# A change to a kernel

A Trainium2 kernel in raw Bass. Each change is traced through the code before it is run; then its result is given, and at the end why.

## The inputs

From the reference program:

~~~python
D_MODEL = 1024
BATCH = 1
SEQ = 256
DEPTH = 2
N_A_LAYERS = DEPTH // 2
N_B_LAYERS = DEPTH - N_A_LAYERS
CHUNK = 128
A_EXPAND = 2
A_WIDTH = A_EXPAND * D_MODEL
A_GROUPS = 16
A_GROUP_DIM = A_WIDTH // A_GROUPS
HEAD_DIM = 64
N_Q_HEADS = D_MODEL // HEAD_DIM
N_KV_HEADS = max(1, N_Q_HEADS // 8)
Q_PER_KV = N_Q_HEADS // N_KV_HEADS
B_WIDTH = N_Q_HEADS * HEAD_DIM
KV_WIDTH = N_KV_HEADS * HEAD_DIM
WINDOW = 128
ROPE_THETA = 10000.0
EPS = 1e-5
DEPTH_2 = 1
N_HEADS_NA = 8
N_HEADS_DIL = 8
D_NA = N_HEADS_NA * HEAD_DIM
D_DIL = N_HEADS_DIL * HEAD_DIM
D_MIX = D_NA + D_DIL
GRID_W = 64
NA_ROWS_MAX = 8
NA_COLS = 16
DIL_CONFIGS = ((128, 1), (512, 4), (2048, 16))
Q_BLOCK = 128
PEER_HEADS = 8
PEER_NKEYS = 128
PEER_N = PEER_NKEYS * PEER_NKEYS
PEER_DKEY = 256
PEER_TOPK = 16
PEER_TOKEN_BLOCK = 128
EPS_2 = 1e-6
_drawn_inputs = setup_inputs
def setup_inputs(seed=0):
    out = dict(first_inputs(seed))
    for name, value in second_inputs(seed + 1).items():
        if name != "x":
            out[name + "_2"] = value
    return out
def setup_inputs(seed=0):
    import zlib
    import numpy as np
    out = dict(_drawn_inputs(seed))
    spreads = {}
    factors = {'a_norm_g': 2.884,
     'a_ln_g': 7.664,
     'a_ln_b': 7.675,
     'a_bs': 3.901,
     'kv_norm_g': 5.844,
     'b_kv': 2.689,
     'b_norm_g': 5.599,
     'b_bq': 6.683,
     'b_sinks': 2.951,
     'norm1_g_2': 3.843,
     'na_rpb_2': 2.723,
     'out_norm_na_g_2': 60.495,
     'out_norm_dil_g_2': 57.524,
     'final_g_2': 22.632,
     'norm2_g_2': 15.012}
    for name, (base, spread) in spreads.items():
        noise = np.random.default_rng([zlib.crc32(name.encode()), seed]).standard_normal(out[name].shape)
        drawn = base * np.exp(spread * noise) if base else spread * noise
        out[name] = __import__('jax').numpy.asarray(drawn.astype(out[name].dtype))
    for name, factor in factors.items():
        out[name] = (out[name] * factor).astype(out[name].dtype)
    return out
~~~

## The kernel

This version passes the check below. Parts that the changes do not touch are left out, as marked.

~~~python
from contextlib import ExitStack
import numpy as np
import concourse.bass as bass
from concourse import mybir
F32 = mybir.dt.float32
F32R = mybir.dt.float32r
U32 = mybir.dt.uint32
ALU = mybir.AluOpType
ACT = mybir.ActivationFunctionType
AX_X = mybir.AxisListType.X
P = 128
T = 256
NT = T // P
D = 1024
KC = D // P
CW = KC * P
AW = 2048
AG = AW // P
HD = 64
NPAIR = 8
NMOD = 6 * D // P
NK = 128
PH = 8
TOPK = 16
# ... lines 25 to 27 left out
RING = 4
C_V, C_UG = 0, AG
C_AOUT = C_UG + 2 * AG
C_KV = C_AOUT + 2 * KC
C_QG = C_KV + 2
C_BOUT = C_QG + 2 * NPAIR
C_V2 = C_BOUT + KC
# ... lines 35 to 41 stand in the diff
LATE = NK - EARLY
NCHUNK = C_UV + 2 * LATE
assert C_WQ % RING == 2 and EARLY % RING == 0 and C_UV % RING == 2
V_AG, V_KG, V_BG, V_BQ, V_BK, V_N1, V_N2 = 0, 8, 16, 24, 32, 33, 41
V_ADAB, V_OG = 49, 49 + NMOD
V_FG = V_OG + 8
NVEC = V_FG + 8
ROWS = [TOPK // (a + 1) for a in range(TOPK)]
STARTS = [sum(ROWS[:a]) for a in range(TOPK)]
NCAND = sum(ROWS)
class Chain:
    def __init__(self, eng, sem):
        self.eng, self.sem, self.n = eng, sem, 0
    def mark(self, ins):
        self.n += 1
        ins.then_inc(self.sem, 1)
        return self.n
    def after(self, n):
        self.eng.wait_ge(self.sem, n)
    def __call__(self, ins):
        self.after(self.mark(ins))
def up(c, g=None, per=1):
    return c if g is None else g * per + c
def tiles(view, c, g=None, per=1, width=1):
    if g is None:
        return view[:, c:c + width]
    n = view.shape[1] // per * per
    grouped = view[:, 0:n].rearrange("p (g j) n -> p g j n", j=per)
    return grouped[:, bass.ds(g + c // per, 1), c % per:c % per + width].rearrange("p a j n -> p (a j) n")
def column(view, c, g=None, per=1):
    if g is None:
        return view[:, c:c + 1]
    n = view.shape[1] // per * per
    return view[:, 0:n].rearrange("p (g j) -> p g j", j=per)[:, bass.ds(g + c // per, 1), c % per]
def two_block_kernel(nc, stream, xT, vecs, cI, cB, rows, wsT, adaT, att_bias, skT, spill, out):
    with ExitStack() as ctx:
        def sb(name, shape, dt=F32):
            return ctx.enter_context(nc.sbuf_tensor(name, shape, dt))
        def sem(name):
            return ctx.enter_context(nc.semaphore(name))
        raw = sb("raw", [P, RING, CW])
        WH = sb("WH", [P, RING, CW], F32R)
        WL = sb("WL", [P, RING, CW], F32R)
        X1H = sb("X1H", [P, KC, T], F32R)
        X1L = sb("X1L", [P, KC, T], F32R)
        idio = sb("idio", [P, 2 * P])
        ident, iota = idio[:, 0:P], idio[:, P:2 * P]
        ones = sb("ones", [P, P])
        vec = sb("vec", [P, NVEC])
        small = sb("small", [P, 168])
        tmp = [sb(f"tmp{i}", [P, T]) for i in range(6)]
# ... lines 93 to 108 stand in the diff
            return nc.alloc_sbuf_tensor_at(name, shape, dt, offset=base + off)
        x = at("x", 0, [P, KC, T])
        uR = at("uR", 8, [P, 2, T])
        X2H = at("X2H", 8, [P, KC, T], F32R)
        X2L = at("X2L", 16, [P, KC, T], F32R)
# ... lines 114 to 143 left out
        on = at("on", 95, [P, NT, P])
        t3 = at("t3", 96, [P, 2, T])
        gr2 = at("gr2", 98, [P, 2, T])
        th = at("th", 100, [P, 2, T])
        F = at("F", 68, [P, KC, T])
# ... lines 149 to 155 stand in the diff
        i16 = at("i16", 74, [P, NT, 2 * PH, TOPK])
        cand = at("cand", 76, [P, NT * PH, NCAND])
        cid = at("cid", 79.5, [P, NT * PH, NCAND])
        best = at("best", 83, [P, NT * PH, TOPK])
        pos = at("pos", 84, [P, NT * PH, TOPK], U32)
        posf = at("posf", 85, [P, NT * PH, TOPK])
        sid = at("sid", 86, [P, NT * PH, TOPK])
        i1 = at("i1", 87, [P, NT * PH, TOPK])
        i2 = at("i2", 88, [P, NT * PH, TOPK])
        sk = at("sk", 99, [P, 2, NK])
        sc2 = at("sc2", 90, [P, NT, NK])
        ix8 = at("ix8", 91, [P, NT, TOPK], U32)
        g2b = at("g2b", 92, [P, D])
        diags = at("diags", 100, [P, KC, P])
        zsum = at("zsum", 91.5, [P, NT * PH])
        posi = at("posi", 104, [P, NT * PH, TOPK], U32)
# ... lines 172 to 187 left out
        ps = ctx.enter_context(nc.psum_tensor("ps", [P, 8, 512], F32))
        raw_in = [sem(f"raw_in{i}") for i in range(RING)]
        h_done, l_done, chunk_done = sem("h_done"), sem("l_done"), sem("chunk_done")
        x_in, c_in, a_in, b_in, sk_in = sem("x_in"), sem("c_in"), sem("a_in"), sem("b_in"), sem("sk_in")
        ada_in = [sem(f"ada_in{i}") for i in range(2)]
        bias_in = [sem(f"bias_in{i}") for i in range(2)]
        ada_used = sem("ada_used")
        dve_link, act_link = sem("dve_link"), sem("act_link")
        sum_ready, psn_ready, m_ready, root_ready, r_ready = (
            sem("sum_ready"), sem("psn_ready"), sem("m_ready"), sem("root_ready"), sem("r_ready"))
        rt_ready, rtok_ready = sem("rt_ready"), sem("rtok_ready")
        ones_ready, cb_ready = sem("ones_ready"), sem("cb_ready")
        sq_ready, sacc_done, x_ready = sem("sq_ready"), sem("sacc_done"), sem("x_ready")
        xg_ready, xh_ready, xl_ready = sem("xg_ready"), sem("xh_ready"), sem("xl_ready")
        yf_ready, yh_ready, yl_ready = sem("yf_ready"), sem("yh_ready"), sem("yl_ready")
        v_out, st_done = sem("v_out"), sem("st_done")
        ln_m, ln_root, xhat_ready = sem("ln_m"), sem("ln_root"), sem("xhat_ready")
        ws_ready, vs_ready, sv_mm = sem("ws_ready"), sem("vs_ready"), sem("sv_mm")
        ur_ready, th_ready = sem("ur_ready"), sem("th_ready")
        gr_ready, sg_ready, svb_ready = sem("gr_ready"), sem("sg_ready"), sem("svb_ready")
        k_ready, v_ready = sem("k_ready"), sem("v_ready")
        qb_ready, rope_mm, rope_s, rope_c, q_ready = (
            sem("qb_ready"), sem("rope_mm"), sem("rope_s"), sem("rope_c"), sem("q_ready"))
        s_mm, s_ready, mx_ready, negm_ready, dsk_ready = (
            sem("s_mm"), sem("s_ready"), sem("mx_ready"), sem("negm_ready"), sem("dsk_ready"))
        p_ready, es_ready, den_ready, rc_ready = sem("p_ready"), sem("es_ready"), sem("den_ready"), sem("rc_ready")
        pt_mm, pt_ready, o_mm, on_ready, ot_mm, ot_done = (
            sem("pt_mm"), sem("pt_ready"), sem("o_mm"), sem("on_ready"), sem("ot_mm"), sem("ot_done"))
        gate_ready = sem("gate_ready")
        qt_ready, sc_mm, sc_ready, sc_used = sem("qt_ready"), sem("sc_mm"), sem("sc_ready"), sem("sc_used")
        tr_mm, spill_done = sem("tr_mm"), sem("spill_done")
# ... lines 219 to 225 stand in the diff
            sem("gelu_ready"), sem("w_ready"), sem("wh_ready"), sem("wl_ready"))
        fin_in, fy_ready, fsum_ready, out_ready, out_done = (
            sem("fin_in"), sem("fy_ready"), sem("fsum_ready"), sem("out_ready"), sem("out_done"))
        ada_sum, ln_r, t_ready, mxs_ready, mt_ready = (
            sem("ada_sum"), sem("ln_r"), sem("t_ready"), sem("mxs_ready"), sem("mt_ready"))
        vg_ready, mg_ready, acc_clear, diag_ready = (
            sem("vg_ready"), sem("mg_ready"), sem("acc_clear"), sem("diag_ready"))
        block = ctx.enter_context(nc.Block())
        @block.sync
        def _(sp):
            def load(c, g=None, group=None, j=0):
                if g is not None or c >= RING:
                    sp.wait_ge(l_done, up(c - RING + 1, g, RING))
                slot = c % RING
                if g is None:
                    sp.dma_start(raw[:, slot, :], stream[c]).then_inc(raw_in[slot], 16)
                else:
                    sp.dma_start(raw[:, slot:slot + 1, :], group[j][:, bass.ds(g, 1), :]).then_inc(raw_in[slot], 16)
# ... lines 244 to 261 left out
            for k, loads in enumerate(later):
                for j in range(RING):
                    load(RING * (k + 1) + j)
                    if j == 1:
                        for dst, src, done in loads:
                            sp.dma_start(dst, src).then_inc(done, 16)
            first = len(later) + 1
            rounds = NCHUNK // RING
            cs = groups(RING * first, rounds - first)
            with sp.Fori(0, rounds - first) as g:
                for j in range(RING):
                    load(RING * first + j, g, cs, j)
            for c in range(RING * rounds, NCHUNK):
                load(c)
            sp.wait_ge(w_ready, LATE)
# ... lines 277 to 283 left out
            sp.wait_ge(out_done, 16 * NT)
        def fours(eng, n, step):
            for j in range(4):
                step(j)
# ... lines 288 to 305 stand in the diff
            ada_pairs = adaT.rearrange("(g j) p n -> j p g n", j=2)
            bias_pairs = att_bias.rearrange("(g j) p n -> j p g n", j=2)
            def load_ada(n, g=None):
                act.wait_ge(ada_used, up(n - 1, g, 2))
                src = adaT[n:n + 1].rearrange("a p n -> p a n") if g is None else ada_pairs[n % 2][:, bass.ds(g + n // 2, 1), :]
                act.dma_start(ada[:, n % 2:n % 2 + 1, :], src).then_inc(ada_in[n % 2], 16)
            def load_bias(m, g=None):
                act.wait_ge(s_ready, up(8 + m - 1, g, 2))
                src = att_bias[m:m + 1].rearrange("a p n -> p a n") if g is None else bias_pairs[m % 2][:, bass.ds(g + m // 2, 1), :]
                act.dma_start(bias[:, m % 2:m % 2 + 1, :], src).then_inc(bias_in[m % 2], 16)
            def hi(c, g=None):
                slot = c % RING
                act.wait_ge(raw_in[slot], up((c // RING + 1) * 16, g, 16))
                if g is not None or c >= RING:
                    act.wait_ge(chunk_done, up(c - RING + 1, g, RING))
                act.activation(WH[:, slot, :], raw[:, slot, :], ACT.Copy).then_inc(h_done, 1)
# ... lines 322 to 326 left out
            for kc in range(KC):
                act.wait_ge(xg_ready, kc + 1)
                act.activation(X1H[:, kc, :], xg0[:, kc, :], ACT.Copy).then_inc(xh_ready, 1)
# ... lines 330 to 334 left out
            def v_step(q, g=None):
                if g is not None or q >= 1:
                    hi(2 * q + 3, g)
                act.wait_ge(chunk_done, up(2 * q + 2, g, 4))
# ... lines 339 to 355 left out
            act.activation(small[:, 166:167], vec[:, 0:1], ACT.Silu).then_inc(act_link, 1)
            def y_high(n, g=None):
                act.wait_ge(yf_ready, up(n + 1, g, 2))
                act.activation(tiles(YH, n, g, 2), tmp[4 + n % 2][:, :].unsqueeze(1), ACT.Copy).then_inc(yh_ready, 1)
# ... lines 360 to 373 left out
            def sq_gained(n, g=None):
                act.wait_ge(x_ready, up(8 + n + 1, g, 4))
                act.wait_ge(sacc_done, up(8 + 2 * n - 1, g, 8))
                act.activation(tmp[4][:, :].unsqueeze(1), tiles(x, n, g, 4), ACT.Square).then_inc(sq_ready, 1)
                act.wait_ge(sacc_done, up(8 + 2 * n, g, 8))
                act.activation(tmp[3][:, :].unsqueeze(1), tiles(x, n, g, 4), ACT.Square,
                               scale=column(vec[:, V_FG:V_FG + 8], n, g, 4)).then_inc(sq_ready, 1)
            def sq_tile(k, src, ready, value, n, g, per):
# ... lines 382 to 384 left out
                act.activation(tmp[4][:, :].unsqueeze(1), tiles(src, n, g, per), ACT.Square).then_inc(sq_ready, 1)
            def aout_after(n, g=None):
                for i, XH in enumerate((X1H, X2H)):
                    act.wait_ge(xg_ready, up(KC + 2 * n + i + 1, g, 4))
                    act.activation(tiles(XH, n, g, 2), tmp[2 * i + n % 2][:, :].unsqueeze(1),
                                   ACT.Copy).then_inc(xh_ready, 1)
# ... lines 391 to 418 left out
            def pt_out(p, g):
# ... lines 420 to 422 left out
                for h in range(2):
                    act.activation(pT[:, h, :, :].rearrange("p k t -> p (k t)"), ps[:, 6 + h, :],
                                   ACT.Copy).then_inc(pt_ready, 1)
            def swa_step(m, g=None):
# ... lines 427 to 429 left out
                if g is not None or m >= 3:
                    act.wait_ge(yf_ready, up(AG + m - 2, g, 2))
                    act.activation(tiles(YH, m - 3, g, 2), tmp[4 + (m + 1) % 2][:, :].unsqueeze(1),
                                   ACT.Copy).then_inc(yh_ready, 1)
# ... lines 434 to 464 left out
            def x1_high(n0):
                for kc in range(KC):
                    act.wait_ge(xg_ready, n0 + kc + 1)
                    act.activation(X1H[:, kc, :], F[:, kc, :], ACT.Copy).then_inc(xh_ready, 1)
# ... lines 469 to 473 left out
            def v2_step(q, g):
                hi(C_V2 + 2 * q + 3, g)
                act.wait_ge(chunk_done, up(C_V2 + 2 * q + 2, g, 4))
                for t in range(NT):
                    act.activation(tiles(vC[:, t, :].rearrange("p (q n) -> p q n", n=T), q, g, 2),
                                   ps[:, q % 2 * 2 + t:q % 2 * 2 + t + 1, 0:T], ACT.Copy).then_inc(v_out, 1)
# ... lines 480 to 483 left out
            def mix_step(m, g=None):
                if m < 8:
                    hi(C_QK + 2 * m + 3, g)
                    act.wait_ge(chunk_done, up(C_QK + 2 * m + 1, g, 4))
                    act.wait_ge(s_mm, up(8 + m - 1, g, 2))
                    act.activation(qs[:, m % 2, :], ps[:, m % 2, 0:T], ACT.Copy).then_inc(qt_ready, 1)
# ... lines 490 to 501 left out
            def norm_high(k):
                for n in range(4 * k, 4 * k + 4):
                    act.wait_ge(yf_ready, AG + 8 + n + 1)
                    act.activation(YH[:, n, :], FY[:, n, :], ACT.Copy).then_inc(yh_ready, 1)
# ... lines 506 to 511 left out
            def cout_step(n, g=None):
                hi(C_COUT + 3 + n, g)
# ... lines 514 to 517 left out
            with act.Fori(1, 2) as g:
# ... lines 519 to 524 left out
            act.wait_ge(act_link, 1)
            link.n = 1
            for i in range(4):
                link(act.activation(xtok[:, i // 2, i % 2 * 512:i % 2 * 512 + 512], ps[:, 4 + i, :], ACT.Copy))
            act.dma_start(spill[:, 0:NT * D], xtok[:, :, :].rearrange("p t n -> p (t n)")).then_inc(spill_done, 16)
            act.wait_ge(tr_mm, 2)
# ... lines 531 to 547 stand in the diff
                for n in range(4):
                    wq_step(n, g)
# ... lines 550 to 585 stand in the diff
                act.wait_ge(chunk_done, C_UV + 1 if g is None and i == 0 else up(C_UV + 2 * i, g, 4))
                if g is not None or i >= 2:
                    act.wait_ge(wl_ready, up(EARLY + i - 1, g, 2))
                act.activation(tmp[i % 2][:, :], ps[:, i % 2, 0:T], ACT.Gelu).then_inc(gelu_ready, 1)
            def w_high(i, g=None):
                act.wait_ge(w_ready, up(i + 1, g, 2))
                act.wait_ge(chunk_done, up(C_UV + 2 * i - 1, g, 4))
                act.activation(wvH[:, i % 2, :], tmp[2 + i % 2][:, :], ACT.Copy).then_inc(wh_ready, 1)
            hi(C_UV + 3)
            gelu(0)
            w_high(0)
            hi(C_UV + 4)
            hi(C_UV + 5)
            def column_step(i, g=None):
                gelu(i, g)
                w_high(i, g)
                hi(C_UV + 4 + 2 * i, g)
# ... lines 603 to 618 left out
        def _(dve):
            link = Chain(dve, dve_link)
            def lo(c, g=None):
                slot = c % RING
                dve.wait_ge(h_done, up(c + 1, g, RING))
                if g is not None or c >= RING:
                    dve.wait_ge(chunk_done, up(c - RING + 1, g, RING))
                dve.tensor_tensor(WL[:, slot, :], raw[:, slot, :], WH[:, slot, :].bitcast(F32),
                                  ALU.subtract).then_inc(l_done, 1)
            def ada_tile(n, g=None):
# ... lines 629 to 634 left out
                dve.tensor_copy(column(modT, n, g, 2), st2).then_inc(ada_used, 1)
# ... lines 636 to 658 left out
            for kc in range(KC):
                dve.wait_ge(xh_ready, kc + 1)
                dve.tensor_tensor(X1L[:, kc, :], xg0[:, kc, :], X1H[:, kc, :].bitcast(F32),
                                  ALU.subtract).then_inc(xl_ready, 1)
# ... lines 663 to 666 left out
            def v_step(q, g=None):
# ... lines 668 to 673 left out
                for t in range(NT):
                    dve.wait_ge(v_out, up(2 * q + t + 1, g, 4))
                    dve.bn_stats(tiles(vst[:, t, :, :], q, g, 2),
                                 tiles(V[:, t, :].rearrange("p (q n) -> p q n", n=T), q, g, 2)).then_inc(st_done, 1)
# ... lines 678 to 690 left out
            for t in range(NT):
                dve.tensor_scalar(V[:, t, :], V[:, t, :], mv[:, 2 * t:2 * t + 1], rstd[:, t:t + 1],
                                  ALU.subtract, ALU.mult).then_inc(xhat_ready, 1)
            def y_low(n, count, src, g, per):
                dve.wait_ge(yh_ready, up(count + 1, g, per))
                dve.tensor_tensor(tiles(YL, n, g, per), src, tiles(YH, n, g, per).bitcast(F32),
                                  ALU.subtract).then_inc(yl_ready, 1)
            def ug_step(n, g=None):
                lo(C_UG + 3 + 2 * n, g)
                dve.wait_ge(chunk_done, up(C_UG + 1 + 2 * n, g, 4))
# ... lines 701 to 704 left out
                dve.wait_ge(chunk_done, up(C_UG + 2 + 2 * n, g, 4))
                dve.tensor_tensor(tmp[n % 2][:, :], ps[:, 2 + n % 2, 0:T], R[:, 0, :], ALU.mult).then_inc(gr_ready, 1)
                dve.wait_ge(sv_mm, up(n + 1, g, 2))
                dve.tensor_tensor(tmp[2 + n % 2][:, :].rearrange("p (c t) -> p c t", c=NT),
                                  ps[:, 4 + n % 2, 0:T].rearrange("p (c t) -> p c t", c=NT),
                                  tiles(bsb, n, g, 2).broadcast_to([P, NT, P]), ALU.add).then_inc(svb_ready, 1)
# ... lines 711 to 719 left out
            def x_low(XL, XH, n, count, src, g, per, cper):
                dve.wait_ge(xh_ready, up(count + 1, g, cper))
                dve.tensor_tensor(tiles(XL, n, g, per), src, tiles(XH, n, g, per).bitcast(F32),
                                  ALU.subtract).then_inc(xl_ready, 1)
# ... lines 724 to 726 left out
            def aout_step(n, g=None):
                lo(C_AOUT + 3 + 2 * n, g)
                lo(C_AOUT + 4 + 2 * n, g)
                dve.wait_ge(chunk_done, up(C_AOUT + 2 + 2 * n, g, 4))
# ... lines 731 to 734 left out
                for i, gain in enumerate((V_KG, V_BG)):
                    dve.tensor_scalar(tmp[2 * i + n % 2][:, :].unsqueeze(1), tiles(x, n, g, 2),
                                      column(vec[:, gain:gain + 8], n, g, 2), None, ALU.mult).then_inc(xg_ready, 1)
# ... lines 738 to 763 left out
            dve.wait_ge(chunk_done, C_KV + 1)
# ... lines 765 to 769 left out
            dve.wait_ge(chunk_done, C_KV + 2)
# ... lines 771 to 774 left out
            def soft_in(p, g, sinks):
# ... lines 776 to 785 left out
                ins = dve.scalar_tensor_tensor(out=s[:, :, :].rearrange("p (h t) k -> p h (t k)", h=2),
                                               in0=ps[:, 4:6, :], scalar=HD ** -0.5, in1=b,
                                               op0=ALU.mult, op1=ALU.add)
                ins.then_inc(s_ready, 1)
# ... lines 790 to 792 left out
                if sinks:
                    sink = tiles(sinkb, p, g, 2)
                    dve.tensor_tensor(mx.unsqueeze(1), mx.unsqueeze(1), sink, ALU.max).then_inc(mxs_ready, 1)
# ... lines 796 to 798 left out
                if sinks:
                    dve.tensor_tensor(dsk.unsqueeze(1), negm.unsqueeze(1), sink, ALU.add).then_inc(dsk_ready, 1)
# ... lines 801 to 818 left out
            def swa_step(m, g=None):
# ... lines 820 to 828 left out
                if m < 8:
                    dve.wait_ge(chunk_done, up(C_QG + 1 + 2 * m, g, 4))
# ... lines 831 to 843 left out
                if m < 8:
                    dve.wait_ge(chunk_done, up(C_QG + 2 + 2 * m, g, 4))
# ... lines 846 to 861 left out
            def bout_step(n, g):
                lo(C_BOUT + 3 + n, g)
                dve.wait_ge(chunk_done, up(C_BOUT + n + 1, g, 4))
# ... lines 865 to 877 left out
            def modulated(k, gains, shifts):
# ... lines 879 to 886 left out
                for kc in range(KC):
                    dve.wait_ge(xh_ready, (3 + k) * KC + kc + 1)
                    dve.tensor_tensor(X1L[:, kc, :], F[:, kc, :], X1H[:, kc, :].bitcast(F32),
                                      ALU.subtract).then_inc(xl_ready, 1)
# ... lines 891 to 897 left out
            def mix_step(m, g=None):
                if m < 8:
                    lo(C_QK + 2 * m + 3, g)
                if g is not None or m >= 3:
                    dve.wait_ge(ot_mm, up(8 + m - 2, g, 2))
                    dve.tensor_copy(tiles(oT, m - 3, g, 2), ps[:, 2 + m % 2:3 + m % 2, T:2 * T]).then_inc(ot_done, 1)
# ... lines 904 to 907 left out
                if m < 8:
                    lo(C_QK + 2 * m + 4, g)
                    dve.wait_ge(chunk_done, up(C_QK + 2 * m + 2, g, 4))
# ... lines 911 to 936 left out
            def cout_step(n, g):
                lo(C_COUT + 3 + n, g)
                dve.wait_ge(chunk_done, up(C_COUT + n + 1, g, 4))
# ... lines 940 to 946 left out
            dve.tensor_tensor(diags[:, :, :], ident.unsqueeze(1).broadcast_to([P, KC, P]),
                              mod[:, 40:48].unsqueeze(2).broadcast_to([P, KC, P]), ALU.mult).then_inc(diag_ready, 1)
            rms(6, D, EPS_B, ps[:, 7, 0:T])
            modulated(1, s2, mod[:, 24:32])
            def top16(rows, firsts, bests, places):
# ... lines 952 to 958 left out
                    link.after(replaced)
                    d.append(link.mark(dve.max(b[:, 8:16], rest)))
                for rest, b, place, second in zip(firsts, bests, places, d):
                    link.after(second)
# ... lines 963 to 969 stand in the diff
                link.after(last)
                dve.tensor_copy(i16[:, :, n, :], ix8[:, :, :]).then_inc(sc_used, 1)
            dve.wait_ge(sc_used, 2 * PH)
            vr = v16[:, :, :, :].rearrange("p t (h q) k -> p (t h) q k", q=2)
            ir = i16[:, :, :, :].rearrange("p t (h q) k -> p (t h) q k", q=2)
            steps_ = [(a, a + 1, ROWS[a], STARTS[a]) for a in range(8)] + [(8, TOPK, 1, STARTS[8])]
            R16 = NT * PH
            for a, b, n, at0 in steps_:
# ... lines 978 to 985 left out
                link.mark(dve.scalar_tensor_tensor(out=cid[:, :, at0:at0 + w], in0=ia, scalar=float(NK), in1=ib,
# ... lines 987 to 994 left out
            dve.tensor_tensor(best[:, :, :], best[:, :, :], zsum[:, :].unsqueeze(2).broadcast_to([P, R16, TOPK]),
                              ALU.subtract).then_inc(exp_in, 1)
            link(dve.tensor_copy(posf[:, :, :], pos[:, :, :]))
            link(dve.tensor_tensor(eq[:, :, :, :].rearrange("p r k c -> p (r k) c"),
                                   posf[:, :, :].rearrange("p r k -> p (r k)").unsqueeze(2)
                                   .broadcast_to([P, R16 * TOPK, NCAND]),
                                   iota[:, 0:NCAND].unsqueeze(1).broadcast_to([P, R16 * TOPK, NCAND]), ALU.is_equal))
            link(dve.tensor_tensor(eq[:, :, :, :], eq[:, :, :, :],
                                   cid[:, :, :].unsqueeze(2).broadcast_to([P, R16, TOPK, NCAND]), ALU.mult))
            link(dve.tensor_reduce(sid[:, :, :], eq[:, :, :, :], AX_X, ALU.add))
            link(dve.tensor_copy(pos[:, :, :], sid[:, :, :]))
            link(dve.tensor_scalar(posi[:, :, :], pos[:, :, :], 7, None, ALU.logical_shift_right))
            link(dve.tensor_scalar(pos[:, :, :], pos[:, :, :], NK - 1, None, ALU.bitwise_and))
            link(dve.tensor_copy(i1[:, :, :], posi[:, :, :]))
            link(dve.tensor_copy(i2[:, :, :], pos[:, :, :]))
            dve.wait_ge(exp_ready, 1)
            link(dve.tensor_reduce(zsum[:, :], best[:, :, :], AX_X, ALU.add))
            link(dve.reciprocal(zsum[:, :], zsum[:, :]))
# ... lines 1013 to 1048 stand in the diff
            def gated(i, g=None):
# ... lines 1050 to 1059 stand in the diff
                dve.tensor_tensor(wvL[:, i % 2, :], tmp[2 + i % 2][:, :], wvH[:, i % 2, :].bitcast(F32),
                                  ALU.subtract).then_inc(wl_ready, 1)
            lo(C_UV + 3)
            gated(0)
            w_low(0)
            lo(C_UV + 4)
            lo(C_UV + 5)
            def column_step(i, g=None):
                gated(i, g)
                w_low(i, g)
                lo(C_UV + 4 + 2 * i, g)
                lo(C_UV + 5 + 2 * i, g)
            column_step(1)
            column_step(2)
            with dve.Fori(1, (LATE - 4) // 2) as g:
# ... lines 1075 to 1081 left out
            dve.wait_ge(chunk_done, NCHUNK)
# ... lines 1083 to 1097 left out
        def _(pool):
# ... lines 1099 to 1103 left out
            def v_affine(n, g=None):
                if g is not None or n >= 2:
                    pool.wait_ge(sv_mm, up(n - 1, g, 2))
                src = Vg[:, n] if g is None else \
# ... lines 1108 to 1168 left out
            with pool.Fori(0, KC) as g:
# ... lines 1170 to 1175 left out
            with pool.Fori(0, 4) as g:
                add_square(24, tmp[5][:, :], g)
            clear(qb[:, 0, :], 5)
            with pool.Fori(0, 4) as g:
                add_square(28, qb[:, 0, :], g)
            pool.wait_ge(psn_ready, 6)
# ... lines 1182 to 1201 stand in the diff
            pe.wait_ge(c_in, 32)
            def product(out_ap, stat, mov, k0=0, first=True, last=True):
                sH, sL, mH, mL = (*stat, *mov)
                for kc in range(KC):
                    for i, (a, b) in enumerate(((sH, mH), (sH, mL), (sL, mH))):
# ... lines 1207 to 1209 left out
            def weight(W, slot, n=1):
                if n == 1:
                    return lambda kc: W[:, slot, kc * P:(kc + 1) * P]
                return lambda kc: W[:, slot:slot + n, kc * P:(kc + 1) * P]
            def acts(X, k0=0):
                return lambda kc: X[:, k0 + kc, :]
            def feature_tile(c, g, bank, XH, XL, k0=0, first=True, last=True):
                pe.wait_ge(l_done, up(c + 1, g, RING))
                mm = product(ps[:, bank, 0:T], (weight(WH, c % RING), weight(WL, c % RING)),
                             (acts(XH, k0), acts(XL, k0)), first=first, last=last)
                mm.then_inc(chunk_done, 1)
            def token_tiles(c, g, bank, XH, XL, n):
                pe.wait_ge(l_done, up(c + n, g, RING))
# ... lines 1223 to 1230 left out
                mm.then_inc(chunk_done, n)
# ... lines 1232 to 1378 left out
            def mix_step(m, g=None):
                if m < 8:
                    pe.wait_ge(v_out, 24) if g is None and m < 2 else pe.wait_ge(qt_ready, up(m - 1, g, 2))
                    feature_tile(C_QK + 2 * m, g, m % 2, X1H, X1L)
                if 1 <= m <= 8:
                    p = m - 1
                    pe.wait_ge(qt_ready, up(p + 1, g, 2))
# ... lines 1386 to 1417 left out
            pe.wait_ge(diag_ready, 1)
            for i in range(2):
                mm = pe.matmul(ps[:, 2 + i, :], ones[:, :],
                               diags[:, 4 * i:4 * i + 4, :].rearrange("p k n -> p (k n)"), start=True, stop=True)
# ... lines 1422 to 1439 stand in the diff
                for n in range(4):
                    wq_step(n, g)
# ... lines 1442 to 1466 stand in the diff
                slot = c % RING
                for t in range(NT):
                    ts_ = slice(t * P, (t + 1) * P)
                    for h in range(2):
                        hs = slice(h * 512, (h + 1) * 512)
                        for i, (a, b) in enumerate(((wvH, WH), (wvH, WL), (wvL, WH))):
                            mm = pe.matmul(ps[:, 4 + 2 * t + h, :], a[:, j % 2, ts_], b[:, slot, hs],
                                           start=(first and i == 0), stop=(last and i == 2),
                                           skip_group_check=True)
                mm.then_inc(chunk_done, 1)
            def up_tile(i, c, g=None):
# ... lines 1478 to 1486 stand in the diff
            with pe.Fori(0, (LATE - 2) // 2) as g:
                for i in (1, 2):
                    up_tile(i + 1, C_UV + 1 + 2 * i, g)
                    down(EARLY + i, C_UV + 2 + 2 * i, g)
            down(NK - 1, NCHUNK - 1, last=True)
def _constants():
    ident = np.eye(P, dtype=np.float32)
    iota = np.tile(np.arange(P, dtype=np.float32), (P, 1))
    half = HD // 2
    perm = np.zeros((P, P), np.float32)
    for f in range(P):
        if f % HD < half:
            perm[f + half, f] = -1.0
        else:
            perm[f - half, f] = 1.0
# ... lines 1502 to 1510 left out
    for span, step in ((128, 1), (512, 4), (2048, 16)):
# ... lines 1512 to 1581 left out
~~~

## The check

Each version is built for the chip and then run in the instruction-level simulator with its race detector on. The run must end, and the outputs must be finite and agree with the reference within bounds. A version can fail by a data race, a semaphore race, a deadlock, NaN or inf, wrong values, a read of memory that it has not written, or a refusal by the build. The simulator fills memory that was never written with NaN and refuses most reads of bytes that still belong to an earlier tile.

## Change 1, to the kernel above

~~~diff
--- before.py
+++ after.py
@@ -35,7 +35,8 @@
 C_QK = C_V2 + KC
 C_COUT = C_QK + 2 * NPAIR
 C_WQ = C_COUT + KC
-EARLY = 20
+TOP = 20
+EARLY = TOP + T // 8
 C_U = C_WQ + 2 * PH
 C_V1 = C_U + EARLY
 C_UV = C_V1 + EARLY
@@ -93,16 +94,15 @@
         base_wv = nc.sbuf_base
         wvH = sb("wvH", [P, 2, T], F32R)
         wvL = sb("wvL", [P, 2, T], F32R)
+        hot_more = sb("hot_more", [P, 6 * NK])
         base = nc.sbuf_base
-        W = sb("W", [P, EARLY, T])
-        G = sb("G", [P, T, LATE])
-        assert nc.lookup_mloc(W).addr == base and nc.lookup_mloc(wvH).addr == base_wv
+        A = sb("A", [P, NK, T])
+        assert nc.lookup_mloc(A).addr == base and nc.lookup_mloc(wvH).addr == base_wv
         base_hot = nc.lookup_mloc(tmp[3]).addr
-        free_slot = (C_V1 + 3) % RING * CW * 4
-        O1 = nc.alloc_sbuf_tensor_at("O1", [P, 8, NK], F32, offset=nc.lookup_mloc(WH).addr + free_slot)
-        O2 = [nc.alloc_sbuf_tensor_at("O2a", [P, 2, 4, NK], F32, offset=base_hot),
-              nc.alloc_sbuf_tensor_at("O2b", [P, 2, 4, NK], F32, offset=nc.lookup_mloc(WL).addr + free_slot)]
-        assert base_hot + 8 * NK * 4 <= base
+        O1 = nc.alloc_sbuf_tensor_at("O1", [P, 8, NK], F32, offset=base_hot)
+        O2a = nc.alloc_sbuf_tensor_at("O2a", [P, 4, NK], F32, offset=base_hot + 8 * NK * 4)
+        O2b = nc.alloc_sbuf_tensor_at("O2b", [P, 2, 4, NK], F32, offset=base_hot + 12 * NK * 4)
+        assert base_hot + 20 * NK * 4 <= base
         def at(name, kib, shape, dt=F32):
             off = int(kib * 1024)
             assert off + int(np.prod(shape[1:])) * 4 <= T * NK * 4, name
@@ -149,7 +149,7 @@
         FY = at("FY", 76, [P, KC, T])
         bias = at("bias", 100, [P, 2, 4 * T])
         vC = at("vC", 108, [P, NT, D])
-        eq = at("eq", EARLY, [P, NT * PH, TOPK, NCAND])
+        eq = at("eq", TOP, [P, NT * PH, TOPK, NCAND])
         qt = at("qt", 68, [P, 2, T])
         sc = at("sc", 70, [P, 2, NT, NK])
         v16 = at("v16", 72, [P, NT, 2 * PH, TOPK])
@@ -219,7 +219,7 @@
         lists_ready, lt_mm, lt_ready, exp_in, exp_ready = (
             sem("lists_ready"), sem("lt_mm"), sem("lt_ready"), sem("exp_in"), sem("exp_ready"))
         hot2_ready = [sem(f"hot2_ready{i}") for i in range(2)]
-        gm_ready = sem("gm_ready")
+        gm_ready, prod_ready = sem("gm_ready"), sem("prod_ready")
         dist_ready, dist2_ready = sem("dist_ready"), sem("dist2_ready")
         hot_ready, gate_mm, gate_out = sem("hot_ready"), sem("gate_mm"), sem("gate_out")
         gelu_ready, w_ready, wh_ready, wl_ready = (
@@ -288,18 +288,14 @@
             with eng.Fori(1, n // 4) as g:
                 for j in range(4):
                     step(j, g)
-        def hot2_in(e, half, g=None):
-            i2s = tmp[2][:, :].rearrange("p (g j) -> p g j", j=4)
-            k = 2 * e + half
-            i2s = i2s[:, k] if g is None else \
-                i2s.rearrange("p (g k) j -> p k g j", k=4)[:, k, bass.ds(g, 1), :].rearrange("p a j -> p (a j)")
+        def hot2_in(e, half):
+            i2s = tmp[2][:, 8 * e + 4 * half:8 * e + 4 * half + 4]
             return iota.unsqueeze(1).broadcast_to([P, 4, NK]), i2s.unsqueeze(2).broadcast_to([P, 4, NK])
-        def rounds(eng, step):
-            step(0)
-            step(1)
-            with eng.Fori(1, T // 16) as g:
-                step(0, g)
-                step(1, g)
+        def in_place(e):
+            return TOP + max(0, e - 1)
+        def gate_bank(e):
+            return 4 + 2 * (e % 2)
+        ROUNDS = T // 8
         @block.scalar
         def _(act):
             link = Chain(act, act_link)
@@ -531,17 +527,22 @@
             for i in range(2):
                 link(act.activation(g2b[:, i * 512:i * 512 + 512], ps[:, 2 + i, :], ACT.Copy))
             act.dma_start(spill[:, NT * D:NT * D + D], g2b[:, :]).then_inc(spill_done, 16)
-            def wq_step(n, g=None):
-                hi(C_WQ + 3 + n, g)
+            def qt_out(n, g=None):
                 act.wait_ge(chunk_done, up(C_WQ + 1 + n, g, 4))
                 if g is not None or n >= 2:
                     act.wait_ge(sc_mm, up(n - 1, g, 4))
                 act.activation(qt[:, n % 2, :], ps[:, n % 2, 0:T], ACT.Copy).then_inc(qt_ready, 1)
+            def sc_out(n, g=None):
                 act.wait_ge(sc_mm, up(n + 1, g, 4))
                 if g is not None or n >= 2:
                     act.wait_ge(sc_used, up(n - 1, g, 4))
                 act.activation(sc[:, n % 2, :, :].rearrange("p t n -> p (t n)"), ps[:, 2 + n % 2, 0:T],
                                ACT.Copy).then_inc(sc_ready, 1)
+            def wq_step(n, g=None):
+                hi(C_WQ + 3 + n, g)
+                qt_out(n, g)
+                if g is not None or n >= 1:
+                    sc_out(n - 1, g)
             for n in range(4):
                 wq_step(n)
             with act.Fori(1, 4) as g:
@@ -550,36 +551,51 @@
             def early_step(j, g=None):
                 hi(C_U + 3 + j, g)
                 act.wait_ge(chunk_done, up(C_U + j + 1, g, 4))
-                act.activation(tiles(W, j, g, 4), ps[:, j % 2:j % 2 + 1, 0:T], ACT.Gelu).then_inc(gelu_ready, 1)
-            fours(act, EARLY, early_step)
+                act.activation(tiles(A, j, g, 4), ps[:, j % 2:j % 2 + 1, 0:T], ACT.Gelu).then_inc(gelu_ready, 1)
+                if g is None and j == 0:
+                    sc_out(2 * PH - 1)
+            fours(act, TOP, early_step)
             act.wait_ge(exp_in, 1)
             act.activation(best[:, :, :], best[:, :, :], ACT.Exp).then_inc(exp_ready, 1)
             act.wait_ge(lt_mm, 1)
             for i in range(3):
                 act.activation(tmp[i][:, :], ps[:, 4 + i, 0:T], ACT.Copy).then_inc(lt_ready, 1)
             act.wait_ge(spill_done, 32)
-            def eight_step(e, g=None):
-                o = O2[1][:, e, :, :].rearrange("p k n -> p (k n)")
-                act.wait_ge(dist_ready, up(e + 1, g, 2))
+            def hot_second(e):
+                o = O2b[:, e % 2, :, :].rearrange("p k n -> p (k n)")
+                act.wait_ge(dist_ready, e + 1)
                 act.activation(o, o, ACT.Square).then_inc(dist2_ready, 1)
-                act.wait_ge(dist2_ready, up(e + 1, g, 2))
+                act.wait_ge(dist2_ready, e + 1)
                 act.activation(o, o, ACT.Relu, bias=ones[:, 0:1], scale=-1.0).then_inc(hot2_ready[1], 1)
-                if g is not None or e >= 1:
-                    gates_out(e - 1, g)
-            def gates_out(e, g=None):
-                for n in range(2):
-                    act.wait_ge(gate_mm, up(8 * e + 4 * n + 4, g, 16))
-                    late = tiles(G[:, :, :].rearrange("p (q t) n -> p q (t n)", t=4), 2 * e + n, g, 4)
-                    act.activation(late.rearrange("p a (t n) -> p (a t) n", t=4),
-                                   ps[:, 2 * (e % 2) + n, :].rearrange("p (t n) -> p t n", t=4)[:, :, EARLY:NK],
-                                   ACT.Copy).then_inc(gate_out, 1)
-            rounds(act, eight_step)
-            gates_out(T // 8 - 1)
-            act.wait_ge(gm_ready, T // 8)
+            def gates_out(e):
+                act.wait_ge(gate_mm, 8 * e + 8)
+                src = ps[:, gate_bank(e):gate_bank(e) + 2, :].rearrange("p b (t n) -> p (b t) n", t=4)
+                act.activation(A[:, in_place(e):NK, 8 * e:8 * e + 8].rearrange("p j t -> p t j"),
+                               src[:, :, in_place(e):NK], ACT.Copy).then_inc(gate_out, 1)
+            def gelu_round(m):
+                j, n = TOP + m, min(T, 8 * (m + 2))
+                act.wait_ge(chunk_done, C_U + j + 1)
+                if m >= 2:
+                    act.wait_ge(prod_ready, m - 1)
+                ins = act.activation(ps[:, 2 + j % 2, 0:n], ps[:, j % 2, 0:n], ACT.Gelu)
+                if n < T:
+                    ins = act.activation(A[:, j, n:T], ps[:, j % 2, n:T], ACT.Gelu)
+                ins.then_inc(gelu_ready, 1)
+            hot_second(0)
+            for e in range(ROUNDS):
+                if e >= 1:
+                    gelu_round(e - 1)
+                hi(C_U + TOP + 3 + e)
+                if e + 1 < ROUNDS:
+                    hot_second(e + 1)
+                gates_out(e)
+            gelu_round(ROUNDS - 1)
+            act.wait_ge(gm_ready, ROUNDS)
+            act.wait_ge(prod_ready, ROUNDS)
             def early_down(j, g=None):
                 if g is not None or j >= 2:
                     act.wait_ge(chunk_done, up(C_V1 + j - 1, g, 4))
-                act.activation(wvH[:, j % 2:j % 2 + 1, :], tiles(W, j, g, 4), ACT.Copy).then_inc(wh_ready, 1)
+                act.activation(wvH[:, j % 2:j % 2 + 1, :], tiles(A, j, g, 4), ACT.Copy).then_inc(wh_ready, 1)
                 hi(C_V1 + 3 + j, g)
             fours(act, EARLY, early_down)
             def gelu(i, g=None):
@@ -963,7 +979,6 @@
                     last = link.mark(dve.max_index(place[:, 8:16], b[:, 8:16], rest))
                 return last
             for n in range(2 * PH):
-                lo(C_WQ + 3 + n)
                 dve.wait_ge(sc_ready, n + 1)
                 last = top16([sc[:, n % 2, t, :] for t in range(NT)], [sc2[:, t, :] for t in range(NT)],
                              [v16[:, t, n, :] for t in range(NT)], [ix8[:, t, :] for t in range(NT)])
@@ -1013,36 +1028,42 @@
             dve.tensor_tensor(best[:, :, :], best[:, :, :], zsum[:, :].unsqueeze(2).broadcast_to([P, R16, TOPK]),
                               ALU.mult).then_inc(lists_ready, 1)
             dve.wait_ge(lt_ready, 3)
-            dve.wait_ge(gelu_ready, EARLY)
-            by_eights = W[:, :, :].rearrange("p j (e t) -> p e t j", t=8)
-            def early_gated(e, g=None):
-                dve.wait_ge(gate_out, up(2 * e + 2, g, 4))
-                if g is None:
-                    w8 = by_eights[:, e]
-                else:
-                    w8 = by_eights.rearrange("p (g k) t j -> p k g t j", k=2)[:, e % 2, bass.ds(g + e // 2, 1)]\
-                        .rearrange("p a t j -> p (a t) j")
-                gates = ps[:, 2 * (e % 2):2 * (e % 2) + 2, :].rearrange("p b (t n) -> p (b t) n", t=4)[:, :, 0:EARLY]
-                dve.tensor_tensor(w8, w8, gates, ALU.mult).then_inc(gm_ready, 1)
-            def eight_step(e, g=None):
-                if g is not None or e >= 2:
-                    early_gated(e - 2, g)
-                    dve.wait_ge(gate_mm, up(8 * e - 12, g, 16))
-                dve.tensor_tensor(O2[0][:, e, :, :], *hot2_in(e, 0, g), ALU.is_equal).then_inc(hot2_ready[0], 1)
+            def gated_round(e):
+                dve.wait_ge(gate_out, e + 1)
+                dve.wait_ge(gelu_ready, in_place(e))
+                gates = ps[:, gate_bank(e):gate_bank(e) + 2, :].rearrange("p b (t n) -> p (b t) n", t=4)
+                done = A[:, 0:in_place(e), 8 * e:8 * e + 8].rearrange("p j t -> p t j")
+                dve.tensor_tensor(done, done, gates[:, :, 0:in_place(e)], ALU.mult).then_inc(gm_ready, 1)
+            def product_round(m):
+                j, n = TOP + m, min(T, 8 * (m + 2))
+                dve.wait_ge(gelu_ready, j + 1)
+                dve.wait_ge(gate_out, min(ROUNDS, m + 2))
+                dve.tensor_tensor(A[:, j, 0:n], A[:, j, 0:n], ps[:, 2 + j % 2, 0:n], ALU.mult).then_inc(prod_ready, 1)
+            for e in range(ROUNDS):
+                if e >= 1:
+                    dve.wait_ge(gate_mm, 8 * e - 4)
+                dve.tensor_tensor(O2a[:, :, :], *hot2_in(e, 0), ALU.is_equal).then_inc(hot2_ready[0], 1)
                 for n in range(8):
-                    if g is not None or e >= 1:
-                        dve.wait_ge(gate_mm, up(8 * e + n - 7, g, 16))
-                    dve.tensor_scalar(O1[:, n, :], iota, column(tmp[1], 8 * e + n, g, 16),
-                                      column(tmp[0], 8 * e + n, g, 16), ALU.is_equal, ALU.mult).then_inc(hot_ready, 1)
-            rounds(dve, eight_step)
-            early_gated(T // 8 - 2)
-            early_gated(T // 8 - 1)
-            dve.wait_ge(gm_ready, T // 8)
+                    if e >= 1:
+                        dve.wait_ge(gate_mm, 8 * e + n - 7)
+                    t = 8 * e + n
+                    dve.tensor_scalar(O1[:, n, :], iota, tmp[1][:, t:t + 1], tmp[0][:, t:t + 1],
+                                      ALU.is_equal, ALU.mult).then_inc(hot_ready, 1)
+                if e >= 1:
+                    gated_round(e - 1)
+                if e >= 2:
+                    product_round(e - 2)
+            gated_round(ROUNDS - 1)
+            product_round(ROUNDS - 2)
+            product_round(ROUNDS - 1)
+            dve.wait_ge(gm_ready, ROUNDS)
+            dve.wait_ge(prod_ready, ROUNDS)
+            dve.wait_ge(l_done, C_V1 + 3)
             def early_down(j, g=None):
                 dve.wait_ge(wh_ready, up(j + 1, g, 4))
                 if g is not None or j >= 2:
                     dve.wait_ge(chunk_done, up(C_V1 + j - 1, g, 4))
-                dve.tensor_tensor(wvL[:, j % 2:j % 2 + 1, :], tiles(W, j, g, 4),
+                dve.tensor_tensor(wvL[:, j % 2:j % 2 + 1, :], tiles(A, j, g, 4),
                                   wvH[:, j % 2:j % 2 + 1, :].bitcast(F32), ALU.subtract).then_inc(wl_ready, 1)
                 lo(C_V1 + 3 + j, g)
             fours(dve, EARLY, early_down)
@@ -1050,10 +1071,8 @@
                 dve.wait_ge(gelu_ready, up(EARLY + i + 1, g, 2))
                 if g is not None or i >= 2:
                     dve.wait_ge(wl_ready, up(EARLY + i - 1, g, 2))
-                gi = G[:, :, i:i + 1] if g is None else \
-                    G[:, :, 1:LATE - 1].rearrange("p t (g j) -> p j t g", j=2)[:, i - 1, :, bass.ds(g, 1)]
-                dve.tensor_tensor(tmp[2 + i % 2][:, :].unsqueeze(2), tmp[i % 2][:, :].unsqueeze(2), gi,
-                                  ALU.mult).then_inc(w_ready, 1)
+                dve.tensor_tensor(tmp[2 + i % 2][:, :].unsqueeze(1), tmp[i % 2][:, :].unsqueeze(1),
+                                  tiles(A, EARLY + i, g, 2), ALU.mult).then_inc(w_ready, 1)
             def w_low(i, g=None):
                 dve.wait_ge(wh_ready, up(EARLY + i + 1, g, 2))
                 dve.wait_ge(chunk_done, up(C_UV + 2 * i - 1, g, 4))
@@ -1182,20 +1201,24 @@
             clear(tmp[5][:, :], 6)
             with pool.Fori(0, KC) as g:
                 add_square(32, tmp[5][:, :], g)
-            pool.wait_ge(l_done, C_U + 3)
-            def early_low(j, g=None):
-                c = C_U + 3 + j
+            pool.wait_ge(l_done, C_WQ + 3)
+            def pool_low(c, g=None):
                 slot = c % RING
                 pool.wait_ge(h_done, up(c + 1, g, RING))
                 pool.tensor_tensor(WL[:, slot, :], raw[:, slot, :], WH[:, slot, :].bitcast(F32),
                                    ALU.subtract).then_inc(l_done, 1)
-            fours(pool, EARLY, early_low)
+            fours(pool, 2 * PH + TOP, lambda n, g=None: pool_low(C_WQ + 3 + n, g))
             pool.wait_ge(lt_ready, 3)
-            def eight_step(e, g=None):
-                if g is not None:
-                    pool.wait_ge(gate_mm, up(8 * e - 8, g, 16))
-                pool.tensor_tensor(O2[1][:, e, :, :], *hot2_in(e, 1, g), ALU.subtract).then_inc(dist_ready, 1)
-            rounds(pool, eight_step)
+            def distance(e):
+                if e >= 2:
+                    pool.wait_ge(gate_mm, 8 * e - 8)
+                pool.tensor_tensor(O2b[:, e % 2, :, :], *hot2_in(e, 1), ALU.subtract).then_inc(dist_ready, 1)
+            distance(0)
+            distance(1)
+            for e in range(ROUNDS):
+                pool_low(C_U + TOP + 3 + e)
+                if e + 2 < ROUNDS:
+                    distance(e + 2)
         @block.tensor
         def _(pe):
             pe.wait_ge(ones_ready, 1)
@@ -1422,18 +1445,21 @@
             mm.then_inc(tr_mm, 1)
             pe.wait_ge(xl_ready, 5 * KC)
             pe.wait_ge(sk_in, 16)
-            def wq_step(n, g=None):
-                pe.wait_ge(qt_ready, up(8 + n - 1, g, 4))
-                feature_tile(C_WQ + n, g, n % 2, X1H, X1L)
+            def key_scores(n, g=None):
                 pe.wait_ge(qt_ready, up(8 + n + 1, g, 4))
-                if g is None and n == 0:
-                    pe.wait_ge(act_link, 7)
                 if g is not None or n >= 2:
                     pe.wait_ge(sc_ready, up(n - 1, g, 4))
                 for t in range(NT):
                     mm = pe.matmul(ps[:, 2 + n % 2, t * P:(t + 1) * P], qt[:, n % 2, t * P:(t + 1) * P],
                                    sk[:, n % 2, :], start=True, stop=True)
                 mm.then_inc(sc_mm, 1)
+            def wq_step(n, g=None):
+                pe.wait_ge(qt_ready, up(8 + n - 1, g, 4))
+                feature_tile(C_WQ + n, g, n % 2, X1H, X1L)
+                if g is None and n == 0:
+                    pe.wait_ge(act_link, 7)
+                if g is not None or n >= 1:
+                    key_scores(n - 1, g)
             for n in range(4):
                 wq_step(n)
             with pe.Fori(1, 4) as g:
@@ -1442,25 +1468,33 @@
             def early_up(j, g=None):
                 if g is not None or j >= 2:
                     pe.wait_ge(gelu_ready, up(j - 1, g, 4))
+                else:
+                    pe.wait_ge(qt_ready, 8 + 2 * PH - 1 + j)
                 feature_tile(C_U + j, g, j % 2, X1H, X1L)
-            fours(pe, EARLY, early_up)
+                if g is None and j == 0:
+                    key_scores(2 * PH - 1)
+            fours(pe, TOP, early_up)
             pe.wait_ge(lists_ready, 1)
             for i, src in enumerate((best, i1, i2)):
                 for t in range(NT):
                     mm = pe.transpose(ps[:, 4 + i, t * P:(t + 1) * P],
                                       src[:, t * PH:(t + 1) * PH, :].rearrange("p h k -> p (h k)"), ident)
             mm.then_inc(lt_mm, 1)
-            def eight_step(e, g=None):
+            pe.wait_ge(lt_ready, 3)
+            for e in range(ROUNDS):
+                if e >= 2:
+                    pe.wait_ge(gm_ready, e - 1)
+                    pe.wait_ge(gate_out, e - 1)
                 for n in range(8):
                     half, k = n // 4, n % 4
                     if k == 0:
-                        if g is not None:
-                            pe.wait_ge(gm_ready, up(e - 1, g, 2))
-                        pe.wait_ge(hot2_ready[half], up(e + 1, g, 2))
-                    pe.wait_ge(hot_ready, up(8 * e + n + 1, g, 16))
-                    pe.matmul(ps[:, 2 * e + half, k * P:(k + 1) * P], O1[:, n, :], O2[half][:, e, k, :],
+                        pe.wait_ge(hot2_ready[half], e + 1)
+                    pe.wait_ge(hot_ready, 8 * e + n + 1)
+                    moving = O2a[:, k, :] if half == 0 else O2b[:, e % 2, k, :]
+                    pe.matmul(ps[:, gate_bank(e) + half, k * P:(k + 1) * P], O1[:, n, :], moving,
                               start=True, stop=True).then_inc(gate_mm, 1)
-            rounds(pe, eight_step)
+                pe.wait_ge(gelu_ready, TOP + e - 1)
+                feature_tile(C_U + TOP + e, None, (TOP + e) % 2, X1H, X1L)
             def down(j, c, g=None, per=2, first=False, last=False):
                 pe.wait_ge(l_done, up(c + 1, g, RING))
                 pe.wait_ge(wl_ready, up(j + 1, g, per))
@@ -1478,9 +1512,10 @@
                 if g is not None or i >= 2:
                     pe.wait_ge(gelu_ready, up(EARLY + i - 1, g, 2))
                 feature_tile(c, g, i % 2, X1H, X1L)
-            pe.wait_ge(lt_ready, 3)
+            pe.wait_ge(gm_ready, ROUNDS)
+            pe.wait_ge(gate_out, ROUNDS)
             fours(pe, EARLY, lambda j, g=None: down(j, C_V1 + j, g, per=4, first=(g is None and j == 0)))
-            pe.wait_ge(gm_ready, T // 8)
+            pe.wait_ge(gelu_ready, EARLY)
             up_tile(0, C_UV)
             up_tile(1, C_UV + 1)
             down(EARLY, C_UV + 2)
~~~

### Trace

**Step 1, the hunks in order.**
- Constants: `TOP` = 20, `EARLY` = 20 + 32 = 52, so `LATE` = 76.
- SBUF: `hot_more` added. `A [P,128,256]` replaces `W` and `G`. `O1`, `O2a`, `O2b` are packed from `tmp[3]`.
- `eq` stays at 20 KiB. `prod_ready` is new. `hot2_in` loses its `g`. `in_place`, `gate_bank`, `ROUNDS` are new.
- ACT: `wq_step` splits into `qt_out`/`sc_out`, one step apart. 20 early tiles, then 32 unrolled rounds with `gelu_round` into banks 2 and 3.
- DVE: `lo` leaves the top-16 loop. `gated_round` and `product_round` are added, and `gated` reads `A`.
- Pool: lows from `C_WQ + 3` to the rounds' end.
- PE: `key_scores` runs one tile late. Gates use banks 4-7, and each round has one up tile.

**Step 2, space.** In bytes: `raw`, `WH`, `WL` 49152; `X1H`, `X1L` 16384; `idio` 1024; `ones` 512; `vec` 113*4 = 452; `small` 672; `tmp` 6144; `wvH`, `wvL` 4096; `hot_more` 3072; `A` 131072. Sum 212580. The limit is about 212,800, so only about 200 remain, and rounding `vec` to 480 leaves a little less. Lines 172 to 187 are left out and cannot be counted. The hot area is 3072 + 4096 + 3072 = 10240 = 20*128*4, so the assert holds with equality.

**Step 3, chunk constants.** `C_WQ % 4` = 2 and 52 % 4 = 0, so `C_UV % 4` = 2. `C_U` to `NCHUNK` is 52 + 52 + 152 = 256 chunks, as before (20 + 20 + 216). The host's stream builder is left out.

**Step 4, who makes `WL`.** DVE's last low before top-16 is `C_WQ+2`; Pool waits `l_done >= C_WQ+3`. `fours` over 36 covers `C_WQ+3` to `C_U+22`, and the rounds cover `C_U+23` to `C_U+54` = `C_V1+2`. DVE resumes after `dve.wait_ge(l_done, C_V1 + 3)`. Both handovers of `l_done` are ordered. Pool does not wait for `chunk_done`, but its `h_done` comes from `hi`, which waited `chunk_done >= c-3`.

**Step 5, the delayed score pipeline.** n=0: PE makes tile 0 and waits `act_link` 7. n=1: tile 1, then `key_scores(0)`. ACT at n=2 waits `sc_mm >= 1` before rewriting `qt[0]`, which `key_scores(0)` read. In the loop at g=1, n=0, `key_scores(-1, g)` waits `qt_ready >= 12` and `sc_ready >= 2`. Index -1 % 2 is 1, right for n=3. Last: `early_up(0)` waits `qt_ready >= 23` (bank 0's reader, n=14), then `key_scores(15)` waits 24. ACT's `sc_out(15)` comes after gelu 0, which needs only `chunk_done C_U+1`, so no cycle forms. Do the removed `lo` waits leave v16 (over `F`) unguarded? `sc_ready` follows `sc_mm`, hence `xl_ready 5*KC`, so `F`'s readers are finished.

**Step 6, hot buffers.** Pool's `distance(e)` waits `gate_mm >= 8e-8`, the end of round e-2, which last read that `O2b` slot. `O2a` waits 8e-4, the first four matmuls of round e-1. `O1[n]` waits 8e+n-7. The overlap with `wvH`/`wvL` is rewritten only after `gm_ready` 32, which follows `gate_out` 32 and `gate_mm` 256. `tmp[0..2]` hold the lists and lie below the area.

**Step 7, gate banks.** Even rounds use banks 4, 5 and odd ones 6, 7. The transposes in banks 4-6 are closed by PE's `lt_ready` 3. Round e waits `gm_ready` and `gate_out` >= e-1, the readers of round e-2. DVE reads only after `gate_out >= e+1`, so ACT and DVE are not in the banks together. `down` waits for both counts at 32.

**Step 8, is each element multiplied once?** Row 20+m takes stored gates from rounds with max(0, e-1) <= m, so e <= m+1 and tokens 0 to 8(m+2) = n. `product_round` covers exactly these, after `gate_out >= m+2`. Tokens n and up hold gelu, and `gated_round(e)` for e >= m+2 covers rows below 20+e-1, which includes 20+m. m=0: n=16. m=15: n=136. m=30 and 31: n=256 and rows 50, 51 wholly stored, with `in_place(31)` = 50. Rows 52 to 127 hold only gates.
Can `gates_out(e)` hit gelu data? The latest such row is 20+e-1, tokens from 8(e+1); the gates write 8e to 8e+7. Disjoint. On DVE, `product_round(e-2)` writes row 18+e and `gated_round(e-1)` rows below 18+e: disjoint too.

**Step 9, banks 0 to 3.** Up tile e waits `gelu_ready >= 19+e`: 19 at e=0 (row 18), 21 at e=2 (row 20), 50 at e=31. Each is the bank's last reader. `gelu_round(m)` writes bank 2 + m%2 after `prod_ready >= m-1`, the product of m-2. Scores had left banks 2 and 3 through ACT's copies, which DVE waited for by `sc_ready` before the `exp_in` that ACT waits on ahead of the rounds. The first activation of a pair has no increment; only the second carries `gelu_ready`. The Trainium skill's PSUM page calls ScalarE's queue strict FIFO and fires increments on completion, but does not word in-order completion between two ACTIVATEs. That leaves some doubt about DVE's read of bank 2 or 3. Both run on one in-order datapath, so no overtaking is shown.

**Step 10, deadlock over one middle round.** ACT at e needs up tile e-1 (PE's round e-1), `prod_ready >= e-2` (DVE iteration e-1), `dist_ready` e+2 (needs gates of e-1) and `gate_mm` 8e+8. PE's round e needs `gm_ready` e-1 from DVE iteration e-1, and `hot_second(e)` from ACT iteration e-1. DVE iteration e-1 ends in `product_round(e-3)`, needing `gelu_ready` 18+e (ACT iteration e-2) and `gate_out` e-1 (same). Everything points backwards. `hi(C_U+23+e)` needs the load behind `l_done >= C_U+20+e`, an older Pool step.

**Step 11, operands and tail.** ACT writes fp32 PSUM; DVE takes one PSUM input per product; Pool touches SBUF only. `gated` reads row 52+i: i=1 with g gives 53+2g, within 64 pairs. `up_tile(0)` waits `gelu_ready` 52, freeing banks 0 and 1. PE's last `down` inside its loop is 54+72 = 126, then 127. DVE had waited `gate_out` 32, so late gates are visible. Old tenants of 20 to 128 KiB are closed by `lt_mm`, `exp_in` and `spill_done` 32, which precede the first `gates_out`.

**Step 12, weighing.** No fault appears in the printed lines. The riskiest new access is the split row of `A` shared by ACT and DVE, closed by `dve.wait_ge(gate_out, min(ROUNDS, m + 2))` and `dve.wait_ge(gelu_ready, in_place(e))`. Residual doubt lies in the about 200 spare bytes and the single increment after two activations. The forecast is that the check passes.

Verdict before the run: it passes the check (chance of passing: 82 in 100).

### Result

The version passed the check. It also gave the right result on a Trainium2 chip.

## Why change 1 passed

A near version failed with a data race:

~~~text
PsumBankConflict: PSUM bank conflict (core 0): DVE READ(ps) and the earlier Activation READ(ps) both use PSUM bank 4, partitions 0-31, and nothing orders them: the earlier instruction is Activation instruction #572 and engine DVE is only synchronized with Activation instructions through #568.
Prior Instruction I-1580 : ACT Activation wait:S[gate_mm]>=8 out=[dt.float32@A_set+5120:[[32768, 128], [1, 8], [256, 108]]] in=[dt.float32@ps_set+2068:[[4096, 128], [128, 8], [1, 108]], 0, 1, 0] func=ActivationFunctionType.Copy  update:S[gate_out]++1
[cut]
~~~

From that version to this one:

~~~diff
--- before.py
+++ after.py
@@ -578,5 +578,5 @@
                 if m >= 2:
                     act.wait_ge(prod_ready, m - 1)
-                ins = act.activation(ps[:, j % 2, T:T + n], ps[:, j % 2, 0:n], ACT.Gelu)
+                ins = act.activation(ps[:, 2 + j % 2, 0:n], ps[:, j % 2, 0:n], ACT.Gelu)
                 if n < T:
                     ins = act.activation(A[:, j, n:T], ps[:, j % 2, n:T], ACT.Gelu)
@@ -1030,5 +1030,5 @@
             dve.wait_ge(lt_ready, 3)
             def gated_round(e):
-                dve.wait_ge(gate_mm, 8 * e + 8)
+                dve.wait_ge(gate_out, e + 1)
                 dve.wait_ge(gelu_ready, in_place(e))
                 gates = ps[:, gate_bank(e):gate_bank(e) + 2, :].rearrange("p b (t n) -> p (b t) n", t=4)
@@ -1039,5 +1039,5 @@
                 dve.wait_ge(gelu_ready, j + 1)
                 dve.wait_ge(gate_out, min(ROUNDS, m + 2))
-                dve.tensor_tensor(A[:, j, 0:n], A[:, j, 0:n], ps[:, j % 2, T:T + n], ALU.mult).then_inc(prod_ready, 1)
+                dve.tensor_tensor(A[:, j, 0:n], A[:, j, 0:n], ps[:, 2 + j % 2, 0:n], ALU.mult).then_inc(prod_ready, 1)
             for e in range(ROUNDS):
                 if e >= 1:
~~~

The easiest place to break is the gate banks. ACT's `gates_out(e)` reads `gate_bank(e)` for rows from `in_place(e)` up, and DVE's `gated_round(e)` reads the same two banks for the rows below. `dve.wait_ge(gate_out, e + 1)` makes DVE's read follow ACT's completed copy.

The near version had `dve.wait_ge(gate_mm, 8 * e + 8)`, the same count on which ACT starts. Both engines were then free to read together. The message names ACT #572, waiting `gate_mm>=8`, with output `A_set+5120`: 20 * 256 = 5120, and 108 rows, so e = 0 and bank 4. The DVE reader is likely `gated_round(0)`, whose rows are 0 to 19.

The rule comes from the message, and the Trainium skill's PSUM page agrees: two engines on one bank and quadrant must be ordered, two reads included. That page records such read pairs raising the collision on silicon with wrong data, so the near version would likely harm a chip run (not run).

Reuse is closed on PE by `pe.wait_ge(gm_ready, e - 1)` and `pe.wait_ge(gate_out, e - 1)`. The shared rows of `A` stay whole because `product_round` waits `min(ROUNDS, m + 2)` on `gate_out` before multiplying tokens 0 to 8(m+2).

The trace in hindsight. The forecast was right. Step 7 decided it: "DVE reads only after `gate_out >= e+1`" is exactly the line whose absence the near version shows. Step 8's token split also recounts correctly: n = 16, 136 and 256 for m = 0, 15 and 30. Step 2 could not count lines 172 to 187, and step 3 had no sight of the stream builder; the build and the right output settle both. Step 9 rested on an inference that two ACTIVATEs complete in order under one increment. The simulator accepts it, and the chip gave the right result, which shows no harm there without proving the order. Step 12 ranked the split row of `A` above the shared bank read that the near version actually broke.

To carry over. When a change lets ACT and DVE each read part of the same PSUM bank and quadrant, check that the later reader waits, directly or through another engine, on something that follows the earlier reader's completion, as `gate_out` does here, not merely on the matmul count on which the earlier reader starts.
